# A change to a kernel

A Trainium2 kernel in Tile. Each change is traced through the code before it is run; then its result is given, and at the end why.

## The inputs

From the reference program:

~~~python
D_MODEL = 1024
BATCH = 1
SEQ = 1024
DEPTH = 1
D_RNN = 1024
RNN_BLOCKS = 8
RNN_BLOCK_W = D_RNN // RNN_BLOCKS
CONV_W = 4
LRU_C = 8.0
N_HEADS = 8
QK_NOPE = 128
QK_ROPE = 64
QK_DIM = QK_NOPE + QK_ROPE
V_DIM = 128
Q_LORA = 256
KV_LORA = 256
ROPE_THETA = 10000.0
Q_BLOCK = 128
N_GROUPS = 8
EXPERTS_PER_GROUP = 8
N_EXPERTS = N_GROUPS * EXPERTS_PER_GROUP
TOP_K = 2
D_EXPERT = 256
MOE_BLOCK = 128
EPS = 1e-6
IN_SPLITS = (D_RNN, D_RNN, Q_LORA, KV_LORA, QK_ROPE, D_MODEL, D_MODEL)
D_IN = D_RNN + D_RNN + Q_LORA + KV_LORA + QK_ROPE + D_MODEL + D_MODEL
kernel_name = "hybrid_rglru_mla_hiermoe_block"
~~~

The reference program's inputs, by name, type and shape:

~~~text
x: float32 [1, 1024, 1024]
positions: int32 [1, 1024]
norm1_g: float32 [1, 1024]
w_in: float32 [1, 1024, 4672]
conv_w: float32 [1, 4, 1024]
conv_b: float32 [1, 1024]
lru_wa: float32 [1, 8, 128, 128]
lru_ba: float32 [1, 1024]
lru_wx: float32 [1, 8, 128, 128]
lru_bx: float32 [1, 1024]
lru_lambda: float32 [1, 1024]
w_rnn_o: float32 [1, 1024, 1024]
q_norm_g: float32 [1, 256]
w_uq: float32 [1, 256, 1536]
kv_norm_g: float32 [1, 256]
w_ukv: float32 [1, 256, 2048]
qk_norm_q_g: float32 [1, 192]
qk_norm_k_g: float32 [1, 192]
w_mla_o: float32 [1, 1024, 1024]
w_out: float32 [1, 1024, 1024]
norm2_g: float32 [1, 1024]
router_wg: float32 [1, 1024, 8]
router_bg: float32 [1, 8]
router_we: float32 [1, 1024, 64]
router_be: float32 [1, 64]
exp_w1: float32 [1, 64, 1024, 256]
exp_w3: float32 [1, 64, 1024, 256]
exp_w2: float32 [1, 64, 256, 1024]
~~~

## The kernel

This version passes the check below. Parts that the changes do not touch are left out, as marked.

~~~python
import contextlib
import math
from contextlib import ExitStack
import numpy as np
import concourse.bass as bass
import concourse.tile as tile
from concourse import mybir
from concourse._compat import with_exitstack
F32 = mybir.dt.float32
F32R = mybir.dt.float32r
BF16 = mybir.dt.bfloat16
I32 = mybir.dt.int32
U32 = mybir.dt.uint32
AF = mybir.ActivationFunctionType
ALU = mybir.AluOpType
AX = mybir.AxisListType
PSUM = bass.MemoryType.PSUM
DRAM = bass.MemoryType.DRAM
S = 1024
D = 1024
NB = S // 128
KD = D // 128
H = 8
DN = 128
DR = 64
DQ = DN + DR
DV = 128
LQ = 256
EPS = 1e-6
CQ0 = 2048
NC3 = 576
NG = 8
# ... lines 33 to 39 stand in the diff
RB = 2
JI = 6
def f32v(ap):
    return ap.bitcast(F32)
@with_exitstack
def block_kernel(ctx, tc, x, positions, norm1_g, w_in, conv_w, conv_b, lru_wa, lru_ba, lru_wx,
                 lru_bx, lru_lambda, w_rnn_o, q_norm_g, w_uq, kv_norm_g, w_ukv, qk_norm_q_g,
                 qk_norm_k_g, w_mla_o, w_out, norm2_g, router_wg, router_bg, router_we, router_be,
                 exp_w1, exp_w3, exp_w2, out):
    nc = tc.nc
    x = x[0]
    out = out[0]
    positions = positions[0]
    (norm1_g, w_in, conv_w, conv_b, lru_wa, lru_ba, lru_wx, lru_bx, lru_lambda, w_rnn_o, q_norm_g,
     w_uq, kv_norm_g, w_ukv, qk_norm_q_g, qk_norm_k_g, w_mla_o, w_out, norm2_g, router_wg,
     router_bg, router_we, router_be, exp_w1, exp_w3, exp_w2) = [
        a[0] for a in (norm1_g, w_in, conv_w, conv_b, lru_wa, lru_ba, lru_wx, lru_bx, lru_lambda,
                       w_rnn_o, q_norm_g, w_uq, kv_norm_g, w_ukv, qk_norm_q_g, qk_norm_k_g,
                       w_mla_o, w_out, norm2_g, router_wg, router_bg, router_we, router_be,
                       exp_w1, exp_w3, exp_w2)]
    def pool_of(**kw):
        if kw.get("space") is not DRAM:
# ... lines 62 to 76 left out
    nc.gpsimd.affine_select(out=ident, in_=ident, compare_op=ALU.not_equal, fill=1.0, base=0,
                            pattern=[[-1, 128]], channel_multiplier=1)
    def rsqrt(out_ap, in_ap, n, cnt):
# ... lines 80 to 82 left out
        yi = tiny.tile([128, n], I32, name="rs_i")
        eng.tensor_single_scalar(yi, vh.bitcast(I32), 1, op=ALU.logical_shift_right)
# ... lines 85 to 100 left out
    def mm3(ps, lh, ll, rh, rl, start, stop):
        nc.tensor.matmul(ps, lh, rh, start=start, stop=False)
        nc.tensor.matmul(ps, lh, rl, start=False, stop=False)
        nc.tensor.matmul(ps, ll, rh, start=False, stop=stop)
# ... lines 105 to 112 left out
    def halt():
        while opened:
            opened.pop().release()
# ... lines 116 to 133 left out
    posi = early.tile([8, 128], I32, name="posi")
    g1b = early.tile([128, D], F32, name="g1b")
# ... lines 136 to 143 left out
    HR = DR // 2
# ... lines 145 to 153 left out
        for tb in range(NB):
# ... lines 155 to 183 left out
    def softplus_consts():
# ... lines 185 to 196 left out
        acc = early.tile([128, 8], F32, name="sp_a")
        nc.vector.memset(acc, 1.0 / 19)
        for n in range(8, -1, -1):
            nc.vector.tensor_tensor(acc, acc, t2, op=ALU.mult)
            nc.vector.tensor_scalar(acc, acc, 1.0 / (2 * n + 1), None, op0=ALU.add)
        nc.vector.tensor_tensor(acc, acc, t, op=ALU.mult)
        mx = early.tile([128, 8], F32, name="sp_m")
        nc.vector.tensor_scalar(mx, lamc, -1.0, 0.0, op0=ALU.mult, op1=ALU.max)
        nc.vector.scalar_tensor_tensor(sp8, acc, 2.0, mx, op0=ALU.mult, op1=ALU.add)
# ... lines 206 to 216 left out
    def prod(ps, w, ah, al):
        wh, wl = w
        for k in range(KD):
            for hf in range(2):
                s_ = slice(hf * 512, hf * 512 + 512)
                nc.tensor.matmul(ps[:, s_], wh[:, k], ah[:, k, s_], start=k == 0, stop=False)
            for hf in range(2):
                s_ = slice(hf * 512, hf * 512 + 512)
                nc.tensor.matmul(ps[:, s_], wh[:, k], al[:, k, s_], start=False, stop=False)
            for hf in range(2):
                s_ = slice(hf * 512, hf * 512 + 512)
                nc.tensor.matmul(ps[:, s_], wl[:, k], ah[:, k, s_], start=False, stop=k == KD - 1)
    with pool_of(name="p1", bufs=2) as p1, pool_of(name="p1w", bufs=1) as p1w, \
# ... lines 230 to 234 left out
        def load_x(tb):
            xts[tb] = p1.tile([128, D], F32, name="xt", bufs=XB)
            nc.sync.dma_start(xts[tb], x[tb * 128:(tb + 1) * 128, :])
        def stage_t(tb):
            xt = xts.pop(tb)
            ss = tiny.tile([128, 1], F32, name="ss")
            u = p1.tile([128, D], F32, name="u", bufs=UB)
            nc.scalar.activation(u, xt, AF.Square, accum_out=ss)
            rs = tiny.tile([128, 1], F32, name="rs")
            rsqrt(rs, ss, 1, D)
# ... lines 245 to 276 left out
        def stage_c(tb):
            cn = cns.pop(tb)
# ... lines 279 to 288 left out
        nc.scalar.dma_start(g1b, bcast(norm1_g, D))
# ... lines 290 to 303 left out
        for tb in range(NB):
# ... lines 305 to 320 left out
        ps = p1c.tile([128, 2, 512], F32, name="pc").rearrange("p a b -> p (a b)")
        prod(ps, load_w(w_in_r[:, :, 0:128]), uTh, uTl)
        nc.scalar.activation(xp0[:, 4:], ps, AF.Copy)
# ... lines 324 to 326 left out
        pt = p1t.tile([128, 512], F32, name="tp")
# ... lines 328 to 331 left out
    def product(w_src, ah, al, pps=pps):
        w = load_w(w_src)
        ps = pps.tile([128, S], F32, name="pp")
        prod(ps, w, ah, al)
        return ps
    with pool_of(name="lw", bufs=2) as lw, pool_of(name="lr", bufs=1) as lr:
# ... lines 338 to 340 left out
        def lru_front(i):
            if i:
                px = product(w_in_r[:, :, i * 128:(i + 1) * 128], uTh, uTl)
            py = product(w_in_r[:, :, 1024 + i * 128:1024 + (i + 1) * 128], uTh, uTl)
# ... lines 345 to 348 left out
            nc.scalar.activation(gl, py, AF.Gelu_apprx_tanh)
# ... lines 350 to 360 left out
            for src, shape, nm in ((wg, [128, 2, 128], "wg"), (xc, [128, S], "xc")):
                hi = lw.tile(shape, F32R, name=nm + "h")
                lo = lw.tile(shape, F32R, name=nm + "l")
# ... lines 364 to 367 left out
        def lru_back(i, st):
            gl, (wgh, wgl, xch, xcl), xc = st
            ba, bx = [pch[:, 40 + 8 * j + i:41 + 8 * j + i] for j in range(2)]
            pg = []
            for a in range(2):
                p_ = pps.tile([128, S], F32, name="pp")
                for n, (w_, x_) in enumerate(((wgh, xch), (wgh, xcl), (wgl, xch))):
                    for hf in range(2):
                        s_ = slice(hf * 512, hf * 512 + 512)
                        nc.tensor.matmul(p_[:, s_], w_[:, a], x_[:, s_], start=n == 0,
# ... lines 378 to 406 left out
    def load_act(pool, pools, src, nm):
        ah = pool.tile([128, KD, S], F32R, name=nm + "h")
        al = pool.tile([128, KD, S], F32R, name=nm + "l")
        for k in range(KD):
            raw = pools.tile([128, S], F32, name="gt")
# ... lines 412 to 422 left out
        c0 = 3648 + n * 128 if n < KD else 2624 + (n - KD) * 128
# ... lines 424 to 435 left out
    def tokens_weights(hp, pool, nm_):
        wq = []
        for nm, src, n in (("q", w_uq_r[:, :, hp * 384:hp * 384 + 384], 384),
                           ("kv", w_ukv_r[:, :, hp * 512:hp * 512 + 512], 512)):
            raw = pool.tile([128, 2, n], F32, name=nm_)
            nc.sync.dma_start(raw, src)
            wh = qw.tile([128, 2, n], F32R, name="wh" + nm)
            wl = qw.tile([128, 2, n], F32R, name="wl" + nm)
# ... lines 444 to 446 left out
        pairs[hp] = {"wq": wq}
# ... lines 448 to 472 left out
    slots, raws = [], {}
# ... lines 474 to 489 left out
    with pool_of(name="hd", bufs=2) as hd, \
# ... lines 491 to 498 left out
        nc.gpsimd.affine_select(out=mask[:, S - 128:S], in_=mask[:, S - 128:S],
                                compare_op=ALU.is_ge, fill=-1.0e30, base=0,
                                pattern=[[-1, 128]], channel_multiplier=1)
        def tokens_start(hp):
            pr = pairs[hp]
            vp = vpo if hp % 2 else vpe
# ... lines 505 to 532 left out
        def tokens_end(pr, hf):
            ssq = pr["ssq"][:, hf * 4:hf * 4 + 4]
            nc.vector.tensor_tensor(ssq[:, :, 2:4], ssq[:, :, 2:4],
                                    sspe[:, hf * 4:hf * 4 + 4, None].to_broadcast([128, 4, 2]),
# ... lines 537 to 542 left out
        gpq = gpe[:, 0][:, None, :].to_broadcast([128, 4, DR])
        def head_chain(pr, j, hf, eng=nc.gpsimd):
# ... lines 545 to 548 left out
            eng.tensor_tensor(ks[:, :, j], ks[:, :, j], rk.to_broadcast([128, 4, DN]),
                                    op=ALU.mult)
            kp = tm.tile([128, 4, 2, DR], F32, name="kp", bufs=2)
            for d in range(2):
                eng.tensor_tensor(kp[:, :, d], kro_, rk.to_broadcast([128, 4, DR]),
                                        op=ALU.mult)
            qp = tm.tile([128, 4, 2, DR], F32, name="qp", bufs=2)
            xg = tm.tile([128, 4, DR], F32, name="xg")
            eng.tensor_tensor(xg, qs[:, :, j, DN:DQ], gpq, op=ALU.mult)
            x1, x2_ = xg[:, :, 0:HR], xg[:, :, HR:DR]
            for a, b, sl_, op in ((x1, x2_, slice(0, HR), ALU.subtract),
                                  (x2_, x1, slice(HR, DR), ALU.add)):
# ... lines 561 to 567 left out
        def head_T(pr, j, hf, which):
            if ("t", j) not in pr:
                pr["t", j] = {nm: hd.tile([128, S], F32R, name=nm)
                              for nm in ("qnh", "qnl", "knh", "knl", "qpe", "kph", "kpl")}
# ... lines 572 to 575 left out
            s_ = slice(hf * 512, hf * 512 + 512)
# ... lines 577 to 583 left out
            if which < 2:
                a, b = (("qnh", "qnl"), ("knh", "knl"))[which]
                gcol = pch[:, 64 + which:65 + which]
                nc.scalar.activation(t[a][:, s_], pt, AF.Copy, scale=gcol)
                nc.vector.scalar_tensor_tensor(t[b][:, s_], pt, gcol, f32v(t[a][:, s_]),
                                               op0=ALU.mult, op1=ALU.subtract)
            elif which == 2:
                hi_of(t["qpe"][:, s_], pt)
                lo_of(t["qpe"][64:128, s_], pt[64:128], t["qpe"][64:128, s_], nc.vector)
            else:
                hi_of(t["kph"][:, s_], pt)
                lo_of(t["kpl"][0:64, s_], pt[0:64], t["kph"][0:64, s_], nc.vector)
        Ps = {}
        quads = {}
        def attn_a(h, qb):
# ... lines 599 to 602 left out
            ps = sps.tile([128, S], F32, name="s")
            w = e if e <= 512 else e // 2
            nw = e // w
            psv = ps.rearrange("p (a b) -> p a b", b=512)[:, 0:nw, 0:w]
# ... lines 607 to 624 left out
        def attn_b(h, qb):
            P = Ps.pop((h, qb))
            o0 = (qb % 2) * 128
            for w in range(qb // 4 + 1):
# ... lines 629 to 637 left out
                hi_of(ph_[:, 0:n, o0:o0 + 128], pt[:, 0:n])
                lo_of(pl_[:, 0:n, o0:o0 + 128], pt[:, 0:n], ph_[:, 0:n, o0:o0 + 128], nc.vector)
        def attn_c(h, g):
# ... lines 641 to 644 left out
            for kb in range(last + 1):
                o0 = 128 if kb == last else 0
                ph_, pl_ = quads[h, g, kb // 4]
                mm3(po[:, o0:256], vh[:, kb], vl[:, kb], ph_[:, kb % 4, o0:256],
                    pl_[:, kb % 4, o0:256], kb == 0, kb == last)
# ... lines 650 to 662 left out
        def bg_work(h):
            hp, j = divmod(h, 2)
# ... lines 665 to 679 left out
            if j == 0:
                if hp + 1 < H // 2:
                    tokens_weights(hp + 1, pp, "P")
                transposes(pairs[hp], 1, 0)
                transposes(pairs[hp], 1, 1)
                if hp + 1 < H // 2:
                    pr = pairs[hp + 1]
                    add(0.0, tokens_start, hp + 1)
# ... lines 688 to 691 left out
            elif hp + 1 < H // 2:
                pr = pairs[hp + 1]
# ... lines 694 to 730 left out
        for n in range(len(seq) + LA):
# ... lines 732 to 746 left out
            if n < len(seq):
                while bg and done / total <= mdone:
# ... lines 749 to 751 left out
                    bg.pop(0)
                    f(*a)
                    done += c
    xs_d = dram.tile([S, D], F32, name="xs_d")
    NT_ = NE // 2
    tab_d = dram.tile([128 * NT_, 4], F32, name="tab_d")
    slots, wp0 = slots
    xgp = open_pool(name="xgp", bufs=1)
# ... lines 760 to 765 left out
    def load_wo(pool, k):
        t = pool.tile([128, 2, D], F32R, name=f"wo{k}")
# ... lines 768 to 771 left out
    for h in range(OE, H):
        hi = xgp.tile([128, S], F32R, name=f"x{2 * (h - OE)}")
        lo = xgp.tile([128, S], F32R, name=f"x{2 * (h - OE) + 1}")
# ... lines 775 to 782 left out
    for i in range(KD):
        if i + 2 < KD:
            load_w2(wp0 if (i + 2) % 3 == 0 else wpool, i + 2, raw_())
        w = w2s.pop(i)
# ... lines 787 to 791 left out
        for k in range(KD):
            for a, b in ((0, 0), (0, 1), (1, 0)):
                for hf in range(2):
                    s_ = slice(hf * 512, hf * 512 + 512)
                    nc.tensor.matmul(pb[:, s_], w[:, a, k], oT[k][b][:, s_],
# ... lines 797 to 805 left out
    close_pool(wpool)
    close_pool(wp0)
    rt = open_pool(name="rt", bufs=1, side="right")
    iota512 = const.tile([128, 512], F32, name="cs")
    nc.gpsimd.iota(iota512, pattern=[[1, 512]], base=0, channel_multiplier=0,
                   allow_small_or_imprecise_dtypes=True)
    eid_all = rt.tile([128, NB, 2], F32, name="eid_all")
    gate_all = rt.tile([128, NB, 2], F32, name="gate_all")
    ov_all = rt.tile([128, NB, 2], F32, name="ov_all")
    rst_all = rt.tile([128, NB], F32, name="rst_all")
    jint = rt.tile([128, 1], I32, name="jint")
    jpos = rt.tile([128, NB * 2], F32, name="jpos")
    jrecs = rt.tile([128, NB * 2, 4], F32, name="jrecs")
    tokid = rt.tile([128, NB], F32, name="tokid")
    nc.gpsimd.iota(tokid, pattern=[[128, NB]], base=0, channel_multiplier=1,
                   allow_small_or_imprecise_dtypes=True)
    tri = rt.tile([128, 128], BF16, name="tri")
    nc.gpsimd.memset(tri, 1.0)
    nc.gpsimd.affine_select(out=tri, in_=tri, compare_op=ALU.is_gt, fill=0.0, base=0,
# ... lines 825 to 838 stand in the diff
    nc.gpsimd.memset(tin[:, :, 0:1], BIG)
    nc.gpsimd.memset(tin[:, :, 3:4], BIG)
    nc.gpsimd.tensor_scalar(tokb, tokid, BIG, None, op0=ALU.add)
    nc.sync.dma_start(tab_d.rearrange("(p a) c -> p (a c)", p=128),
                      tin.rearrange("p a c -> p (a c)"))
    g2col = const.tile([128, KD], F32, name="g2col")
    nc.gpsimd.dma_start(g2col, norm2_g.rearrange("(p k) -> p k", k=KD))
# ... lines 846 to 856 stand in the diff
            pool_of(name="r", bufs=2, side="right") as rp, \
            pool_of(name="xps", bufs=2, space=PSUM) as xps, \
            pool_of(name="t2ps", bufs=2, space=PSUM) as t2ps, \
            pool_of(name="rps", bufs=1, space=PSUM) as rps:
        wr = wo.tile([128, KD, 72], F32, name="wr")
        nc.gpsimd.dma_start(wr[:, :, 0:8], router_wg.rearrange("(k p) c -> p k c", p=128))
        nc.gpsimd.dma_start(wr[:, :, 8:72], router_we.rearrange("(k p) c -> p k c", p=128))
        rb = wo.tile([128, 72], F32, name="rb")
        nc.gpsimd.dma_start(rb[:, 0:8], bcast(router_bg, 8))
        nc.gpsimd.dma_start(rb[:, 8:72], bcast(router_be, 64))
# ... lines 867 to 875 stand in the diff
                nc.sync.dma_start(xt, x[tb * 128:tb * 128 + 128, :])
                ms = (xo if tb % 2 else xe).tile([128, 2, KD, 128], F32R, name="ms")
                for kh in range(2):
                    ksl = slice(kh * 4, kh * 4 + 4)
                    src = mg[tb // 2][:, ksl, tb % 2 * 128:tb % 2 * 128 + 128]
                    early_ = tb == 0 and kh == 0
                    with tc.high_priority(offset=tc.tile_snap_priority() - marks["b"] + 1) \
                            if early_ else contextlib.nullcontext():
                        hi_of(ms[:, 0, ksl], src)
                        lo_of(ms[:, 1, ksl], src, ms[:, 0, ksl], nc.vector)
                blk[tb] = xt, ms, xps.tile([128, D], F32, name="px")
            xt, ms, px = blk[tb]
            for k in range(*((0, 2), (2, KD))[half]):
                for a, b in ((0, 0), (0, 1), (1, 0)):
                    for hf in range(2):
                        s_ = slice(hf * 512, hf * 512 + 512)
                        nc.tensor.matmul(px[:, s_], ms[:, a, k], wos[k][:, b, s_],
                                         start=k == 0 and a + b == 0, stop=k == KD - 1 and a == 1)
        def route(tb):
            xt, ms, px = blk.pop(tb)
# ... lines 896 to 903 stand in the diff
            warm(30, tri)
            ss = tiny.tile([128, 2], F32, name="ss")
            for hf in range(2):
                s_ = slice(hf * 512, hf * 512 + 512)
                nc.vector.tensor_tensor(xt[:, s_], xt[:, s_], px[:, s_], op=ALU.add)
                junk = wo.tile([128, 512], BF16, name="junk", bufs=2)
                nc.scalar.activation(junk, xt[:, s_], AF.Square, accum_out=ss[:, hf:hf + 1])
            nc.scalar.dma_start(xs_d[tsl, :], xt)
            nc.scalar.dma_start(out[tsl, :], xt)
            nc.vector.tensor_tensor(ss[:, 0:1], ss[:, 0:1], ss[:, 1:2], op=ALU.add)
            rec = rp.tile([128, 2, 4], F32, name="rec", bufs=4)
            nc.vector.memset(rec, 0.0)
            rst = rst_all[:, tb:tb + 1]
            rsqrt(rst, ss[:, 0:1], 1, D)
            nc.vector.tensor_copy(rec[:, :, 2], rst.to_broadcast([128, 2]))
            nc.vector.tensor_copy(rec[:, :, 0], tokid[:, tb:tb + 1].to_broadcast([128, 2]))
            uT2 = xgp.tile([128, KD, 128], F32, name=f"x{3 + tb % 2}")
            for hf in range(2):
                pt = t2ps.tile([128, 4, 128], F32, name="tp")
# ... lines 923 to 929 left out
            if tb:
                first_tile(*blk["late"])
            if tb == 0:
                nc.gpsimd.tensor_tensor(wr, wr, g2c[:, :, None].to_broadcast([128, KD, 72]),
# ... lines 934 to 937 left out
            lg = rp.tile([128, 72], F32, name="lg")
            nc.vector.scalar_tensor_tensor(lg, pl, rst, rb, op0=ALU.mult, op1=ALU.add)
            gm8 = rp.tile([128, 8], F32, name="gm8")
            gi8 = rp.tile([128, 8], U32, name="gi8")
            nc.vector.max(gm8, lg[:, 0:8])
            nc.vector.max_index(gi8, gm8, lg[:, 0:8])
            gif = rp.tile([128, 1], F32, name="gif")
            nc.vector.tensor_copy(gif, gi8[:, 0:1])
            if tb < NB - 1:
                yield
            last = tb == NB - 1
            pk = pks[:, 0:64]
            ohg = rp.tile([128, 8], F32, name="ohg")
            nc.vector.tensor_scalar(ohg, iota512[:, 0:8], gif, None, op0=ALU.is_equal)
            em = rp.tile([128, 8, 8], F32, name="em")
            nc.vector.tensor_tensor(em, lg[:, 8:72].rearrange("p (g e) -> p g e", g=8),
                                    ohg[:, :, None].to_broadcast([128, 8, 8]), op=ALU.mult)
            ein = rp.tile([128, 8], F32, name="ein")
            nc.vector.reduce_sum(ein, em.rearrange("p g e -> p e g"), axis=AX.X)
            e8 = rp.tile([128, 8], F32, name="e8")
            ei8 = rp.tile([128, 8], U32, name="ei8")
            nc.vector.max(e8, ein)
            nc.vector.max_index(ei8, e8, ein)
            eif = rp.tile([128, 2], F32, name="eif")
            nc.vector.tensor_copy(eif, ei8[:, 0:2])
            eid = eid_all[:, tb]
            nc.vector.scalar_tensor_tensor(eid, gif.to_broadcast([128, 2]), 8.0, eif, op0=ALU.mult,
                                           op1=ALU.add)
            gB = rp.tile([128, 2], F32, name="gB")
# ... lines 967 to 969 left out
            nc.vector.scalar_tensor_tensor(gB, gB, -BIG, tokb[:, tb:tb + 1].to_broadcast([128, 2]),
                                           op0=ALU.mult, op1=ALU.add)
            oh = rp.tile([128, 2, 64], F32, name="oh")
            nc.vector.tensor_tensor(oh, iota512[:, 0:64][:, None, :].to_broadcast([128, 2, 64]),
                                    eid[:, :, None].to_broadcast([128, 2, 64]), op=ALU.is_equal)
            oh64 = rp.tile([128, 64], BF16, name="oh64")
            nc.vector.tensor_tensor(oh64, oh[:, 0], oh[:, 1], op=ALU.add)
            if tb:
                nc.tensor.matmul(pk, ones, acc, start=True, stop=False)
            nc.tensor.matmul(pk, tri, oh64, start=tb == 0, stop=True)
            warm(25, oh64)
            ngm = rp.tile([128, 1], F32, name="ngm")
            nc.vector.tensor_scalar(ngm, gm8[:, 0:1], -1.0, None, op0=ALU.mult)
            ge = rp.tile([128, 8], F32, name="ge")
            gs = rp.tile([128, 1], F32, name="gs")
            nc.scalar.activation(ge, lg[:, 0:8], AF.Exp, bias=ngm, accum_out=gs)
            nem = rp.tile([128, 1], F32, name="nem")
            nc.vector.tensor_scalar(nem, e8[:, 0:1], -1.0, None, op0=ALU.mult)
            ee = rp.tile([128, 2], F32, name="ee")
            nc.scalar.activation(ee, e8[:, 0:2], AF.Exp, bias=nem)
            hi4 = rp.tile([128, 1], F32, name="hi4")
            nc.vector.tensor_scalar(hi4, gif, 4.0, float(64 * NT_ - 4), op0=ALU.is_ge, op1=ALU.mult)
            nc.vector.tensor_tensor(hi4, hi4, gif, op=ALU.add)
            ps_ = rp.tile([128, 2], F32, name="ps_")
            nc.vector.tensor_scalar(ps_, eif, 4.0, hi4, op0=ALU.mult, op1=ALU.add)
            m1 = rp.tile([128, 2, 64], F32, name="m1")
            nc.vector.tensor_tensor(m1, oh, pk[:, None, :].to_broadcast([128, 2, 64]),
                                    op=ALU.mult)
            re = rp.tile([128, 2], F32, name="re")
            nc.vector.reduce_sum(re, m1, axis=AX.X)
            ovf = ov_all[:, tb]
# ... lines 1001 to 1009 stand in the diff
            for j in range(2):
                nc.vector.tensor_tensor(rec[:, j, 3:4], gB[:, j:j + 1], oB[:, 1 - j:2 - j],
                                        op=ALU.min)
            rec0 = rp.tile([128, 2, 4], F32, name="rec0")
            for c in (0, 3):
                nc.vector.tensor_scalar(rec0[:, :, c], rec[:, :, c], -BIG, None, op0=ALU.add)
            den = rp.tile([128, 1], F32, name="den")
            nc.vector.scalar_tensor_tensor(den, ee[:, 0:1], ee[:, 1:2], gs, op0=ALU.add,
                                           op1=ALU.mult)
            nc.vector.reciprocal(den, den)
# ... lines 1020 to 1035 stand in the diff
                sc = nc.gpsimd.indirect_dma_start(
                    out=tab_d, out_offset=bass.IndirectOffsetOnAxis(ap=pos, axis=0),
                    in_=rec[:, j], in_offset=None, bounds_check=128 * NT_ - 1, oob_is_err=False)
# ... lines 1039 to 1044 stand in the diff
                rest = route(tb - 1)
                next(rest)
            product(tb, 1)
            if tb:
                for _ in rest:
                    pass
        for _ in route(NB - 1):
            pass
    close_pool(wop)
    w1_r = exp_w1.rearrange("e (p k) f -> e p k f", k=KD)
    w3_r = exp_w3.rearrange("e (p k) f -> e p k f", k=KD)
    w2_r = exp_w2.rearrange("e (p k) c -> e p k c", k=2)
# ... lines 1057 to 1072 stand in the diff
    st = {}
    nw = [0]
# ... lines 1075 to 1083 stand in the diff
        if c < OE:
            return slots.tile([128, 2048], F32, name=f"c{c}")
        if c < OE + 4:
# ... lines 1087 to 1107 stand in the diff
                for o in others:
                    tc.declare_no_dep(ins.ins, o.ins, reason="their rows differ")
        moved.setdefault(t, []).append(ins)
# ... lines 1111 to 1119 stand in the diff
            pt = ps.tile([128, 4, 128], F32, name=pname)
            for kk in range(4):
                nc.tensor.transpose(pt[:, kk, 0:n], x_r[:, hf * 4 + kk], ident[0:n, 0:n])
            nc.vector.tensor_tensor(
                xT[:, hf * 4:hf * 4 + 4, 0:n], pt[:, :, 0:n],
                g2col[:, hf * 4:hf * 4 + 4, None].to_broadcast([128, 4, n]), op=ALU.mult)
    def select(t):
        xT = rows_("T").rearrange("p (k t) -> p k t", k=KD)
        features(st["xg", t], 128, xT, cps, "c")
        st["xT", t] = xT
    def load(t, srcs):
        for src in srcs:
            for j in range(2):
                c = wchunk()
                nc.sync.dma_start(c, src[expert_of(t, j)].rearrange("p k f -> p (k f)"))
                st.setdefault(("w", t), []).append(c)
    def load_halves(t):
        cs = [wchunk() for j in range(4)]
        st["w", t] += cs
        for hf in range(2):
# ... lines 1140 to 1143 left out
        for s_ in (slice(0, 512), slice(512, 1024)):
            for j, c in enumerate(cs[2:]):
                nc.sync.dma_start(c.rearrange("p (k c) -> p k c", k=2)[:, :, s_],
                                  w2_r[expert_of(t, j), :, :, s_])
    def gated(ph, rst, hs):
        nc.scalar.activation(hs, ph[:, 0:256], AF.Silu, scale=rst)
        nc.vector.scalar_tensor_tensor(hs, ph[:, 256:512], rst, hs, op0=ALU.mult, op1=ALU.mult)
    def gemm1(t):
        xT = st.pop(("xT", t))
        w = st["w", t]
        ph = hps.tile([128, 512], F32, name="ph")
        for wi in range(2):
            for k in range(KD):
                for j in range(2):
                    nc.tensor.matmul(
                        ph[64 * j:64 * j + 64, wi * 256:wi * 256 + 256],
# ... lines 1160 to 1162 left out
        hs = eh.tile([128, 256], F32, name="hs")
        gated(ph, rec_of(t, 2), hs)
        st["hs", t] = hs
    def turn(t):
        hs = st.pop(("hs", t))
        pt = tps2.tile([128, 2, 128], F32, name="pt")
        for kk in range(2):
            nc.tensor.transpose(pt[:, kk], hs.rearrange("t (p k) -> t k p", k=2)[:, kk], ident)
        hT = eh.tile([128, 2, 128], F32, name="hT")
        nc.scalar.activation(hT, pt, AF.Copy)
        st["hT", t] = hT
    def gemm2(t):
        hT = st.pop(("hT", t))
        w2 = st["w", t][4:]
        xo = st["xg", t]
        for hf in range(2):
            py = yps.tile([128, 512], F32, name="py")
            for kk in range(2):
                for j in range(2):
                    o_ = kk * D + hf * 512
                    nc.tensor.matmul(py[64 * j:64 * j + 64], hT[:, kk, 64 * j:64 * j + 64],
                                     w2[j][:, o_:o_ + 512], start=kk == 0, stop=kk == 1)
# ... lines 1185 to 1192 stand in the diff
        ohv = const.tile([128, P2, 64], BF16, name="kro")
        nc.vector.tensor_tensor(ohv, i64, eidf[:, :, None].to_broadcast([128, P2, 64]),
# ... lines 1195 to 1202 stand in the diff
        pt = cps.tile([128, 512], F32, name="c")
        for tb in range(NB):
            for b in range(tb):
                nc.tensor.matmul(pk[:, tb], ones, ohb[:, b], start=b == 0, stop=False)
            nc.tensor.matmul(pk[:, tb], tri, ohb[:, tb], start=tb == 0, stop=True)
        for b in range(NB):
            nc.tensor.matmul(pt[:, 0:64], ones, ohb[:, b], start=b == 0, stop=b == NB - 1)
        m = rows_("T").rearrange("p (a e) -> p a e", e=64)
        m4 = m.rearrange("p (a b) e -> p a b e", b=2)
        for j in range(2):
            nc.vector.tensor_tensor(m4[:, :, j], oh4[:, :, j], pk, op=ALU.mult)
        ro = jt[:, 0:P2]
        nc.vector.reduce_sum(ro, m, axis=AX.X)
        nji = jt[:, 192:256].bitcast(I32)
        nc.vector.tensor_scalar(nji, pt[:, 0:64], 63.0, None, op0=ALU.add)
        nc.vector.tensor_single_scalar(nji, nji, 6, op=ALU.logical_shift_right)
        njf = jt[:, 256:320]
        nc.vector.tensor_copy(njf, nji)
        inc = jt[:, 320:384]
        nc.vector.tensor_tensor_scan(inc, onef, njf, 0.0, op0=ALU.mult, op1=ALU.add)
        nc.vector.tensor_scalar(jint, inc[:, 63:64], -1.0, 0.0, op0=ALU.add, op1=ALU.max)
        nc.vector.tensor_tensor(inc, inc, njf, op=ALU.subtract)
        nc.vector.tensor_tensor(m, ohv, inc[:, None, :].to_broadcast([128, P2, 64]), op=ALU.mult)
        bs = jt[:, 384:384 + P2]
        nc.vector.reduce_sum(bs, m, axis=AX.X)
        nc.vector.scalar_tensor_tensor(ro, bs, 64.0, ro, op0=ALU.mult, op1=ALU.add)
        nc.vector.scalar_tensor_tensor(ro, ovfl, BIG, ro, op0=ALU.mult, op1=ALU.add)
        nc.vector.tensor_scalar(jpos, ro, -BIG, None, op0=ALU.add)
        nc.vector.memset(jrecs, 0.0)
        r4 = jrecs.rearrange("p (a b) c -> p a b c", b=2)
        for j in range(2):
            nc.vector.tensor_scalar(r4[:, :, j, 0], tokid, -BIG, None, op0=ALU.add)
            nc.vector.tensor_copy(r4[:, :, j, 3], rst_all)
        nc.vector.tensor_copy(jrecs[:, :, 1], gate_all.rearrange("p a b -> p (a b)"))
        nc.vector.tensor_copy(jrecs[:, :, 2], eidf)
    def job_rec(jp, ps, op, onm):
        pt = ps.tile([128, 512], F32, name="c")
        for c in range(4):
            oh = op.tile([128, 4, 64], F32, name=onm)
            c4 = slice(c * 4, c * 4 + 4)
            nc.vector.tensor_tensor(oh, iota512[:, 0:64][:, None, :].to_broadcast([128, 4, 64]),
                                    jpos[:, c4][:, :, None].to_broadcast([128, 4, 64]),
                                    op=ALU.is_equal)
            for q in range(4):
                nc.tensor.matmul(pt[0:64, 0:4], oh[:, q], jrecs[:, c * 4 + q],
                                 start=c + q == 0, stop=c + q == 6)
        rec = jp.tile([64, 4], F32, name="jrec")
        nc.vector.tensor_copy(rec, pt[0:64, 0:4])
        nc.vector.tensor_scalar(rec[:, 0:1], rec[:, 0:1], BIG, None, op0=ALU.add)
        ji = jp.tile([64, 2], I32, name="ji")
        nc.vector.tensor_copy(ji[:, 0:1], rec[:, 0:1])
        nc.vector.tensor_copy(ji[:, 1:2], rec[:, 2:3])
# ... lines 1255 to 1266 stand in the diff
            t = wtile()
# ... lines 1268 to 1277 stand in the diff
        ph = ps[1].tile([128, 512], F32, name=pname[1])
        for wi in range(2):
            for k in range(KD):
# ... lines 1281 to 1298 stand in the diff
                o_ = kk * D + hf * 512
# ... lines 1300 to 1311 stand in the diff
    for t in range(NT_):
        if t == 1:
# ... lines 1314 to 1320 stand in the diff
        gather_out(t)
        if t == JI:
            next(job)
        if 3 <= t + 2 < NT_ - 1:
            load(t + 2, (w1_r, w3_r, w2_r))
        elif t + 2 == NT_ - 1:
            load(t + 2, (w1_r,))
            load_halves(t + 2)
        if t in (JI + 2, JI + 3):
            next(job)
# ... lines 1331 to 1341 stand in the diff
    scatter(NT_ - 1)
    for p_ in (cps, yps, tps2, hps, eh, eg, ew):
# ... lines 1344 to 1351 stand in the diff
            rec, ji = job_rec(jb, jps, jb, "joh")
            wn = iter(range(8))
            def wt():
                return jb.tile([128, 2048], F32, name=f"jw{next(wn)}")
            for _ in job_run(rec, ji, jb, wt, (jps, jps, jps, jpy), ("c", "ph", "pt", "py"),
                             jbt.get):
                pass
    halt()
_INS = ["x", "positions", "norm1_g", "w_in", "conv_w", "conv_b", "lru_wa", "lru_ba", "lru_wx",
        "lru_bx", "lru_lambda", "w_rnn_o", "q_norm_g", "w_uq", "kv_norm_g", "w_ukv",
        "qk_norm_q_g", "qk_norm_k_g", "w_mla_o", "w_out", "norm2_g", "router_wg", "router_bg",
        "router_we", "router_be", "exp_w1", "exp_w3", "exp_w2"]
def kernel(**inputs):
    import concourse.bacc as bacc
    from concourse.bass_utils import run_bass_kernel_spmd
    nc = bacc.Bacc("TRN2", target_bir_lowering=False, num_devices=1)
    arrays, args = {}, []
    for name in _INS:
        a = np.ascontiguousarray(inputs[name])
        arrays[f"in_{name}_dram"] = a
        args.append(nc.dram_tensor(f"in_{name}_dram", a.shape, mybir.dt.from_np(a.dtype),
                                   kind="ExternalInput").ap())
    args.append(nc.dram_tensor("out_0_dram", (1, S, D), F32, kind="ExternalOutput").ap())
# ... lines 1375 to 1378 left out
~~~

## The check

Each version is built for the chip and then run in the instruction-level simulator with its race detector on. The run must end, and the outputs must be finite and agree with the reference within bounds. A version can fail by a data race, a semaphore race, a deadlock, NaN or inf, wrong values, a read of memory that it has not written, or a refusal by the build. The simulator fills memory that was never written with NaN and refuses most reads of bytes that still belong to an earlier tile. Tile gives a tile its slot at its first write; tiles of one tag take their slots in the order in which the code first writes them, while other ready work may be reordered; a deadlock over slots is found when the kernel is built.

## Change 1, to the kernel above

~~~diff
--- before.py
+++ after.py
@@ -33,7 +33,7 @@
 NE = 64
 DE = 256
 BIG = 1048576.0
-NW = 19
+NW = 20
 PMS = [6]*10
 JQ = 7
 WB = (1, 2)
@@ -825,14 +825,13 @@
                             pattern=[[1, 128]], channel_multiplier=-1)
     ones = rt.tile([128, 128], BF16, name="ones")
     nc.gpsimd.memset(ones, 1.0)
-    rec_0 = rt.tile([128, 4], F32, name="rec_0")
-    tok_0 = rt.tile([128, 2], I32, name="tok_0")
+    rec_0 = rt.tile([128, 2, 4], F32, name="rec_0")
+    tok_0 = rt.tile([128, 2, 2], I32, name="tok_0")
     nc.gpsimd.memset(rec_0, 0.0)
-    nc.gpsimd.memset(rec_0[:, 0:1], BIG)
-    nc.gpsimd.memset(rec_0[:, 3:4], BIG)
+    nc.gpsimd.memset(rec_0[:, :, 0:4:3], BIG)
     tokb = rt.tile([128, NB], F32, name="tokb")
-    iota0 = rt.tile([128, 128], F32, name="iota0")
-    nc.gpsimd.iota(iota0, pattern=[[NT_, 128]], base=0, channel_multiplier=0,
+    iota0 = rt.tile([128, 256], F32, name="iota0")
+    nc.gpsimd.iota(iota0, pattern=[[1, 2], [NT_, 128]], base=0, channel_multiplier=0,
                    allow_small_or_imprecise_dtypes=True)
     tin = rt.tile([128, NT_, 4], F32, name="tin")
     nc.gpsimd.memset(tin, 0.0)
@@ -846,11 +845,24 @@
     g2c = const.tile([128, KD], F32, name="g2c")
     nc.gpsimd.dma_start(g2c, norm2_g.rearrange("(k p) -> p k", p=128))
     blk = {}
+    ring = {}
+    pools = {}
     def rows_in(xg, at, src=xs_d):
-        return nc.gpsimd.indirect_dma_start(
+        return tc.keep_in_program_order(nc.gpsimd.indirect_dma_start(
             out=xg, out_offset=None, in_=src,
             in_offset=bass.IndirectOffsetOnAxis(ap=at, axis=0),
-            bounds_check=S - 1, oob_is_err=False)
+            bounds_check=S - 1, oob_is_err=False))
+    def rows_(kind):
+        i = ring[kind] = ring.get(kind, -1) + 1
+        if kind == "T":
+            return xgp.tile([128, D], F32, name=f"x{3 + i % 2}")
+        nm = ("x2", "x0", "o0", "o1", "x1")[i % 5]
+        xg = (xgp if nm[0] == "x" else pools["eg"]).tile([128, D], F32, name=nm)
+        if i < 5:
+            m = nc.gpsimd.memset(xg, 0.0)
+            if i > 1:
+                tc.keep_in_program_order(m)
+        return xg
     with pool_of(name="xe", bufs=1, side="right") as xe, \
             pool_of(name="xo", bufs=1, side="right") as xo, \
             pool_of(name="wo", bufs=1, side="right") as wo, \
@@ -867,9 +879,13 @@
         pks = rps.tile([128, 512], F32, name="pk")
         acc = wo.tile([128, 64], BF16, name="acc")
         def first_tile(oh0, rec):
-            for j in range(2):
-                nc.tensor.matmul(pks[:, 128:132], oh0[:, j], rec[:, j], start=j == 0, stop=j == 1)
-            nc.vector.tensor_tensor(rec_0, rec_0, pks[:, 128:132], op=ALU.add)
+            for t in range(2):
+                for j in range(2):
+                    nc.tensor.matmul(pks[:, 128 + 4 * t:132 + 4 * t],
+                                     oh0[:, j, t * 128:t * 128 + 128], rec[:, j], start=j == 0,
+                                     stop=j == 1)
+            r_ = rec_0.rearrange("p t c -> p (t c)")
+            nc.vector.tensor_tensor(r_, r_, pks[:, 128:136], op=ALU.add)
         def product(tb, half):
             if half == 0:
                 xt = xgp.tile([128, D], F32, name=f"x{tb % 3}")
@@ -896,8 +912,7 @@
             tsl = slice(tb * 128, tb * 128 + 128)
             if tb == NB - 1:
                 blk["warm"] = xps.tile([128, D], F32, name="px")
-                blk["xg"] = xgp.tile([128, D], F32, name="x2")
-                nc.gpsimd.memset(blk["xg"], 0.0)
+                blk["xg"] = [rows_("x") for t in range(2)]
             def warm(n, lhsT):
                 for _ in range(n if tb == NB - 1 else 0):
                     nc.tensor.matmul(blk["warm"][0:lhsT.shape[1], 0:128], lhsT, ones, start=True, stop=True)
@@ -1001,9 +1016,9 @@
             nc.vector.tensor_scalar(ovf, re, 64.0, None, op0=ALU.is_ge)
             nc.vector.scalar_tensor_tensor(ps_, re, float(NT_), ps_, op0=ALU.mult, op1=ALU.add)
             nc.vector.scalar_tensor_tensor(ps_, ovf, BIG, ps_, op0=ALU.mult, op1=ALU.add)
-            oh0 = rp.tile([128, 2, 128], F32, name="oh0")
-            nc.vector.tensor_tensor(oh0, iota0[:, None, :].to_broadcast([128, 2, 128]),
-                                    ps_[:, :, None].to_broadcast([128, 2, 128]), op=ALU.is_equal)
+            oh0 = rp.tile([128, 2, 256], F32, name="oh0")
+            nc.vector.tensor_tensor(oh0, iota0[:, None, :].to_broadcast([128, 2, 256]),
+                                    ps_[:, :, None].to_broadcast([128, 2, 256]), op=ALU.is_equal)
             oB = rp.tile([128, 2], F32, name="oB")
             nc.vector.scalar_tensor_tensor(oB, ovf, -BIG, tokb[:, tb:tb + 1].to_broadcast([128, 2]),
                                            op0=ALU.mult, op1=ALU.add)
@@ -1020,16 +1035,6 @@
             nc.vector.tensor_scalar(gate_all[:, tb], ee, den, None, op0=ALU.mult)
             nc.vector.tensor_copy(rec[:, :, 1], gate_all[:, tb])
             nc.vector.tensor_copy(rec0[:, :, 1:3], rec[:, :, 1:3])
-            if tb == NB - 1:
-                first_tile(oh0, rec0)
-                blk["tok"] = nc.vector.tensor_copy(tok_0, rec_0[:, 0:4:3])
-                blk["g0"] = rows_in(blk["xg"], tok_0[:, 0:1])
-                warm(30, oh64)
-            blk["late"] = oh0, rec0
-            if tb == 0:
-                nc.vector.tensor_copy(acc, oh64)
-            else:
-                nc.vector.tensor_tensor(acc, acc, oh64, op=ALU.add)
             for j in range(2):
                 pos = rp.tile([128, 1], I32, name=f"pos{j}", bufs=4)
                 nc.vector.tensor_copy(pos, ps_[:, j:j + 1])
@@ -1039,6 +1044,17 @@
                 for o in blk.setdefault("tab", []):
                     tc.declare_no_dep(sc.ins, o.ins, reason="each pair has a row of its own")
                 blk["tab"].append(sc)
+            if tb == NB - 1:
+                first_tile(oh0, rec0)
+                blk["tok"] = nc.vector.tensor_copy(tok_0, rec_0[:, :, 0:4:3])
+                for t in range(2):
+                    rows_in(blk["xg"][t], tok_0[:, t, 0:1])
+                warm(30, oh64)
+            blk["late"] = oh0, rec0
+            if tb == 0:
+                nc.vector.tensor_copy(acc, oh64)
+            else:
+                nc.vector.tensor_tensor(acc, acc, oh64, op=ALU.add)
         for tb in range(NB):
             product(tb, 0)
             if tb:
@@ -1057,16 +1073,15 @@
     P2 = NB * 2
     ew = open_pool(name="ew", bufs=1)
     eg = open_pool(name="eg", bufs=1)
+    pools["eg"] = eg
     eh = open_pool(name="eh", bufs=2)
     hps = open_pool(name="hps", bufs=2, space=PSUM)
     tps2 = open_pool(name="tps2", bufs=1, space=PSUM)
     yps = open_pool(name="yps", bufs=2, space=PSUM)
     cps = open_pool(name="cps", bufs=3, space=PSUM)
-    onef = eg.tile([128, 64], F32, name="onef")
-    nc.gpsimd.memset(onef, 1.0)
     rec_all = eg.tile([128, NT_, 4], F32, name="rec_all")
-    nc.gpsimd.dma_start(rec_all.rearrange("p a c -> p (a c)"),
-                      tab_d.rearrange("(p a) c -> p (a c)", p=128))
+    tc.keep_in_program_order(nc.gpsimd.dma_start(rec_all.rearrange("p a c -> p (a c)"),
+                                                 tab_d.rearrange("(p a) c -> p (a c)", p=128)))
     toki = eg.tile([128, 2, NT_], I32, name="toki")
     for j in range(2):
         nc.vector.tensor_copy(toki[:, j], rec_all[:, :, 3 * j])
@@ -1075,9 +1090,9 @@
     def expert_of(t, j):
         return (t % 4 + 4 * j) * 8 + t // 4
     def rec_of(t, c):
-        return rec_0[:, c:c + 1] if t == 0 else rec_all[:, t, c:c + 1]
+        return rec_0[:, t, c:c + 1] if t < 2 else rec_all[:, t, c:c + 1]
     def tok_of(t, j=0):
-        return tok_0[:, j:j + 1] if t == 0 else toki[:, j, t:t + 1]
+        return tok_0[:, t, j:j + 1] if t < 2 else toki[:, j, t:t + 1]
     def wchunk():
         c = nw[0] % NW
         nw[0] += 1
@@ -1087,21 +1102,9 @@
             return mrg.tile([128, 2048], F32, name=f"m{c - OE}")
         return ew.tile([128, 2048], F32, name=f"w{c}")
     moved = {}
-    ring = {}
-    def rows_(kind):
-        i = ring[kind] = ring.get(kind, -1) + 1
-        if kind == "T":
-            return xgp.tile([128, D], F32, name=f"x{3 + i % 2}")
-        i = (i + 1) % 6
-        if 1 <= i <= 3:
-            return eg.tile([128, D], F32, name=f"o{i}")
-        return xgp.tile([128, D], F32, name=f"x{(2, 0, 1)[i % 3]}")
     def gather(t):
-        xg = rows_("x")
-        if t < 6:
-            nc.gpsimd.memset(xg, 0.0)
-        rows_in(xg, tok_of(t))
-        st["xg", t] = xg
+        st["xg", t] = rows_("x")
+        rows_in(st["xg", t], tok_of(t))
     def unordered(ins, t):
         for t2, others in moved.items():
             if (t - t2) % 4:
@@ -1111,9 +1114,9 @@
     def gather_out(t):
         unordered(rows_in(st["xg", t], tok_of(t, 1), out), t)
     def scatter(t):
-        unordered(nc.gpsimd.indirect_dma_start(
+        unordered(tc.keep_in_program_order(nc.gpsimd.indirect_dma_start(
             out=out, out_offset=bass.IndirectOffsetOnAxis(ap=tok_of(t), axis=0),
-            in_=st.pop(("xg", t)), in_offset=None, bounds_check=S - 1, oob_is_err=False), t)
+            in_=st.pop(("xg", t)), in_offset=None, bounds_check=S - 1, oob_is_err=False)), t)
     def features(xg, n, xT, ps, pname):
         x_r = xg[0:n].rearrange("t (p k) -> t k p", k=KD)
         for hf in range(2):
@@ -1185,8 +1188,9 @@
             s_ = slice(hf * 512, hf * 512 + 512)
             nc.vector.scalar_tensor_tensor(xo[:, s_], py, rec_of(t, 1), xo[:, s_],
                                            op0=ALU.mult, op1=ALU.add)
+    pin = tc.keep_in_program_order
     def job_table():
-        ov = eg
+        scr = rows_("x")
         eidf = eid_all.rearrange("p a b -> p (a b)")
         ovfl = ov_all.rearrange("p a b -> p (a b)")
         i64 = iota512[:, 0:64][:, None, :].to_broadcast([128, P2, 64])
@@ -1195,8 +1199,10 @@
                                 op=ALU.is_equal)
         nc.vector.tensor_tensor(ohv, ohv, ovfl[:, :, None].to_broadcast([128, P2, 64]),
                                 op=ALU.mult)
-        ohb = ov.tile([128, NB, 64], BF16, name="ohb")
-        jt = ov.tile([128, 512], F32, name="jt")
+        jt = scr[:, 0:512]
+        ohb = scr[:, 512:768].bitcast(BF16).rearrange("p (a e) -> p a e", a=NB)
+        onef = scr[:, 768:832]
+        nc.vector.memset(onef, 1.0)
         oh4 = ohv.rearrange("p (a b) e -> p a b e", b=2)
         nc.vector.tensor_tensor(ohb, oh4[:, :, 0], oh4[:, :, 1], op=ALU.add)
         pk = cps.tile([128, NB, 64], F32, name="c")
@@ -1255,12 +1261,11 @@
         return rec, ji
     def job_move(ji, t, to_sb):
         at = bass.IndirectOffsetOnAxis(ap=ji[:, 0:1], axis=0)
-        if to_sb:
-            return nc.gpsimd.indirect_dma_start(out=t, out_offset=None, in_=out, in_offset=at,
-                                                bounds_check=S - 1, oob_is_err=False)
-        return nc.gpsimd.indirect_dma_start(out=out, out_offset=at, in_=t, in_offset=None,
-                                            bounds_check=S - 1, oob_is_err=False)
-    def job_run(rec, ji, jp, wtile, ps, pname, rows):
+        i, o = (None, at) if to_sb else (at, None)
+        return pin(nc.gpsimd.indirect_dma_start(out=t if to_sb else out, out_offset=i,
+                                                in_=out if to_sb else t, in_offset=o,
+                                                bounds_check=S - 1, oob_is_err=False))
+    def job_run(rec, ji, hp, wtile, ps, pname, rows):
         e = nc.sync.value_load(ji[0:1, 1:2], min_val=0, max_val=NE - 1)
         wts = []
         for src in (w1_r, w3_r, w2_r):
@@ -1268,10 +1273,10 @@
             nc.sync.dma_start(t, src[bass.ds(e, 1)].rearrange("o p k f -> p (o k f)"))
             wts.append(t)
         jx = rows("x")[0:64]
-        nc.gpsimd.indirect_dma_start(
+        pin(nc.gpsimd.indirect_dma_start(
             out=jx, out_offset=None, in_=xs_d,
             in_offset=bass.IndirectOffsetOnAxis(ap=ji[:, 0:1], axis=0),
-            bounds_check=S - 1, oob_is_err=False)
+            bounds_check=S - 1, oob_is_err=False))
         yield
         uT = rows("T").rearrange("p (k t) -> p k t", k=KD)
         features(jx, 64, uT, ps[0], pname[0])
@@ -1281,18 +1286,15 @@
                 nc.tensor.matmul(ph[0:64, wi * 256:wi * 256 + 256], uT[:, k, 0:64],
                                  wts[wi][:, k * 256:k * 256 + 256], start=k == 0,
                                  stop=k == KD - 1)
-        hs = jp.tile([64, 256], F32, name="jhs")
+        hs = hp.tile([128, 256], F32, name="hs")[0:64]
         gated(ph[0:64], rec[:, 3:4], hs)
         yield
         pt = ps[2].tile([128, 2, 128], F32, name=pname[2])
         for kk in range(2):
             nc.tensor.transpose(pt[:, kk, 0:64], hs.rearrange("t (p k) -> t k p", k=2)[:, kk],
                                 ident[0:64, 0:64])
-        hT = jp.tile([128, 2, 64], F32, name="jhT")
+        hT = hp.tile([128, 2, 128], F32, name="hT")[:, :, 0:64]
         nc.scalar.activation(hT, pt[:, :, 0:64], AF.Copy)
-        yield
-        jo = jx
-        job_move(ji, jo, True)
         for hf in range(2):
             py = ps[3].tile([128, 512], F32, name=pname[3])
             for kk in range(2):
@@ -1300,12 +1302,15 @@
                 nc.tensor.matmul(py[0:64], hT[:, kk], wts[2][:, o_:o_ + 512], start=kk == 0,
                                  stop=kk == 1)
             s_ = slice(hf * 512, hf * 512 + 512)
-            nc.vector.scalar_tensor_tensor(jo[:, s_], py[0:64], rec[:, 1:2], jo[:, s_],
-                                           op0=ALU.mult, op1=ALU.add)
+            nc.vector.tensor_scalar(jx[:, s_], py[0:64], rec[:, 1:2], None, op0=ALU.mult)
+        yield
+        jo = rows("xo" if rows != rows_ else "x")[0:64]
+        job_move(ji, jo, True)
+        nc.vector.tensor_tensor(jo, jo, jx, op=ALU.add)
         job_move(ji, jo, False)
         yield
-    st["xg", 0] = blk["xg"]
-    gather(1)
+    for t in range(2):
+        st["xg", t] = blk["xg"][t]
     for t in range(3):
         load(t, (w1_r, w3_r, w2_r))
     select(0)
@@ -1314,7 +1319,7 @@
             with tc.issue_after(blk["tok"].ins):
                 job_table()
             jrec, ji = job_rec(eg, cps, const, "kro")
-            job = job_run(jrec, ji, eg, wchunk, (cps, hps, tps2, yps), ("c", "ph", "pt", "py"),
+            job = job_run(jrec, ji, eh, wchunk, (cps, hps, tps2, yps), ("c", "ph", "pt", "py"),
                           rows_)
         if t + 2 < NT_:
             gather(t + 2)
@@ -1331,11 +1336,11 @@
         gemm1(t)
         if t + 1 < NT_:
             select(t + 1)
-        if t:
-            turn(t - 1)
-            gemm2(t - 1)
-            scatter(t - 1)
-        if t == JI + 4:
+        for u in ((0,) if t == 0 else (t - 1,) if t > 1 else ()):
+            turn(u)
+            gemm2(u)
+            scatter(u)
+        if t == JI + 3:
             next(job)
     turn(NT_ - 1)
     gemm2(NT_ - 1)
@@ -1344,8 +1349,10 @@
         close_pool(p_)
     with pool_of(name="jb", bufs=1) as jb, pool_of(name="jps", bufs=1, space=PSUM) as jps, \
             pool_of(name="jpy", bufs=2, space=PSUM) as jpy:
-        jbt = {n: jb.tile([128, D], F32, name="j" + n) for n in ("x", "T")}
-        nc.gpsimd.memset(jbt["x"], 0.0)
+        jbt = {n: jb.tile([128, D], F32, name="j" + n) for n in ("x", "T", "xo")}
+        for n in ("x", "xo"):
+            nc.gpsimd.memset(jbt[n], 0.0)
+        pin = lambda i: i
         nj = nc.values_load(jint[0:1, 0:1], min_val=0, max_val=NE + 32)
         with tc.For_i(0, nj) as it:
             nc.vector.tensor_scalar(jpos, jpos, -64.0, None, op0=ALU.add)
~~~

### Trace

1. The diff, in order.
 - `NW` 19→20: a weight chunk `w19`.
 - `rec_0` [128,2,4], `tok_0` [128,2,2], `iota0` 256 columns, one strided memset.
 - `ring`, `pools`, `rows_` move ahead of the routing; five row buffers x2, x0, o0, o1, x1; `rows_in` pinned.
 - `first_tile` fills two records in `pks[:, 128:136]`.
 - `route(7)` takes two row tiles; `oh0` doubles.
 - The late block moves behind the table scatters.
 - `onef` leaves `eg`; the `rec_all` DMA is pinned; `rec_of` and `tok_of` use `rec_0` and `tok_0` for t<2.
 - `job_table` uses a ring buffer for `jt`, `ohb`, `onef`.
 - `job_run` shares tags `hs`, `hT` in `eh`, takes a separate `jo`, and is stepped differently.
 - Tile 0 turns and scatters in iteration 0; `jbt` gains `xo`; `pin` becomes identity for the tail loop.

2. Records. Do the one-hots select the right rows? The pattern `[[1, 2], [NT_, 128]]` gives t + 32p at column 128t+p. `ps_` is 4*e + (g, or g+2044 for g>=4) + 32*rank. Group 0, e 0, rank 5 gives 160, column 5 of t=0; group 1 gives 161, column 133, so t=1. Group 4 gives 2048, p=64. An overflow adds BIG and matches nothing. Each matmul takes 128 columns of `oh0`, and `rec_0` flattens to 8 columns against `pks[:, 128:136]`. `0:4:3` names columns 0 and 3, which start at BIG, and `rec0` adds token minus BIG. The values are right.

3. PSUM. Does the second `start` lose the first sum? Both matmuls of t=0 are issued before t=1 starts, and the Trainium skill (PSUM page) says that `first_mm` clears bits and not data. The completed sum at 128:132 survives. The definition of `pl` is in left-out lines, so whether it touches 132:136 cannot be seen.

4. First ring trips. i=0 is x2 (last used by tb=5) and i=1 is x0 (tb=6). `route(6)` is exhausted before `route(7)` starts, so x0's readers precede in code. i=2 is o0 at t=0, after `pools["eg"] = eg`. At t=1, i=3 is o1 for `job_table` and i=4 is x1. All five are memset on their first turn, so skipped rows hold no NaN. The o1 memset is full width, hence unwritten `jt` columns are zero.

5. Later trips. Does any row tile wait on a release behind it in the pinned order?
 - t=2: gather(4), i=5, x2; scatter(0) came at t=0.
 - t=3: gather(5), x0; scatter(1) at t=2.
 - t=4: gather(6), o0; scatter(2) at t=3.
 - t=5: gather(7), o1; `job_table` ended at t=1.
 - t=6: gather(8), i=9, x1; scatter(3) at t=4. The job's `jx`, i=10, x2; scatter(4) at t=5.
 - t=7: gather(9), x0; scatter(5) at t=6.
 - t=8: gather(10), o0; t=9: gather(11), o1.
 - end of t=9: `jo`, i=14, x1; scatter(8) came just before.
 - t=10: gather(12), x2; `jx` was last read in the addition at the end of t=9.
 - From there each holder's last use came at least one iteration before, up to gather(31) at t=29.
 Every release is earlier in code. No cycle.

6. Scratch contents. `ohb` is 256 fp32 words = 512 bf16 = 8*64. `jt` reaches column 400 of 512, `onef` is 768:832, written before the scan. When gather(7) leaves padding rows alone, they hold small floats, int bits that read as subnormals, and bf16 pairs of 0 or 1: all finite, and the scatter skips those rows.

7. Tag `hs`, two slots. hs6 A, hs7 B, the job's at t=8 A, then hs8 needs B, which `turn(7)` frees later in code. Is that a cycle? `turn(7)` needs hs7, the single `pt` slot and an `hT` slot; none depends on gated(8), so it is ready work and may go ahead. The job's slot is freed at t=9 before hs9. For `hT`, hT7 then the job's then hT8 go through two slots with consumers in order. The scheduler has a way through.

8. Weight ring. Tiles 0..7 use chunks 0..47, the job 48..50, tiles 8 and 9 use 51..62, and tile 10 uses 63..68. Chunk 68 shares slot 8 with 48, whose reader is the job step of t=8; chunk 70 shares with 50, read by the job at t=9. Those readers do not need tile 10 or 11, so the loads merely wait.

9. Job stepping. Four yields, and four calls: t=6, 8, 9, and the end of 9. `pin` and `rows_` are closures read at call time, so the tail loop sees the identity. `rows != rows_` gives `"xo"` there, present in `jbt` and memset. `jx` gets `py` times the gate, `jo` gets `out` rows, then the sum: same arithmetic as before, with at most one PSUM tensor per Vector instruction.

10. DRAM order. `job_move` is not in `moved`, so no dependency is waived for it. But gather_out(9) has read `out` before the job's update, and scatter(9) writes afterwards. A token whose overflowed expert is the job's and whose other expert is in tile 9 (groups 1 and 5, e=2) would lose the job's share. Before, the job ended at t=10 and the same window lay over tile 10, groups 2 and 6. The first job is the lowest overflowing expert; whether it lies in group 1 or 5 depends on the data, which is not printed. This stays open, as possible only.

11. Order of the early gathers. `rows_in` of tiles 0 and 1 follows the last table scatter, and the pinned `rec_all` DMA follows them. Its data dependency is on scatters already ahead. `out` is written by `route` before gather_out(0) and (1), tracked on `out`. Scatter(0) at t=0 only moves before gather_out(1), a different group.

12. Space. In `eg`: minus 4096 (a row buffer), 1024 (`ohb`), 2048 (`jt`), 1024 (`jhs`), 512 (`jhT`), 256 (`onef`) = 8960 bytes freed. Added: 8192 for `w19`, 512 for `iota0`, 24 for the records = 8728. The expert phase does not grow in raw bytes. In routing, `oh0` adds 2*1024 bytes plus 536; that total cannot be formed from the printed lines. The tail adds 4096 after `ew` closed.

13. Weighing. No fault certain on every schedule appears. The riskiest new access is the job's read-modify-write of `out` at the end of t=9, ordered by kept dependencies but inside tile 9's window; next come the unprinted `pl` columns and the routing space. The ring and slot counts close by the scatters of step 5. The forecast is a pass with moderate confidence, wrong values being the main alternative.

Verdict before the run: it passes the check (chance of passing: 69 in 100).

### Result

The version passed the check.

## Why change 1 passed

A near version deadlocked:

~~~text
DeadlockException: Deadlock detected!
Tile o0_12025 (needed by I-12028, InstDMACopy from kernel.py::851) is waiting for a slot of tag 'o0' (without tag= or offset=, a tile's tag is its name) of pool 'eg' (bufs=1); all of that tag's slots are held by o0_11619.
Tile o1_12113 (needed by I-12116, InstDMACopy from kernel.py::851) is waiting for a slot of tag 'o1' (without tag= or offset=, a tile's tag is its name) of pool 'eg' (bufs=1); all of that tag's slots are held by o1_11740.
[cut]
~~~

From that version to this one:

~~~diff
--- before.py
+++ after.py
@@ -1341,5 +1341,5 @@
             gemm2(u)
             scatter(u)
-        if t == JI + 4:
+        if t == JI + 3:
             next(job)
     turn(NT_ - 1)
~~~

The risky place is the job's last step, where `jo` takes a row tile while `jx` is still live, because `nc.vector.tensor_tensor(jo, jo, jx, op=ALU.add)` reads both. `rows_` rotates over `("x2", "x0", "o0", "o1", "x1")`, and `jx` is number 10, so it is x2. With `if t == JI + 3`, the step runs at the end of t=9 after gathers up to tile 11, so `jo` is number 14, x1. The holder of x1 was tile 8, whose scatter comes just before it. Tile 12 then takes x2 as number 15, after the addition has released `jx`.

With `JI + 4`, gather(12) takes number 14, and `jo` becomes number 15, x2. Its first write waits for `jx`'s slot, which only the addition behind that write can free. `job_move` is not in `moved`, so its accesses to `out` keep their dependencies, and later scatters, which write `out`, wait too. The message fits: the gathers for tiles 14 (o0) and 15 (o1) wait on slots that tiles 10 and 11 hold, whose scatters stand behind it. The x2 wait itself is likely in the cut part.

That a tile gets its slot at its first write is stated in the check. That the slot stays held until the tile's last use fits the build's message together with the code's ring.

On a chip. No chip run of this version is shown, and a pass in the simulator leaves that open.

The trace in hindsight. The forecast was right. Step 5 decided it: it gave `jx` number 10 on x2 and `jo` number 14 on x1, and saw gather(12) take x2 only after the addition. One number in step 12 is short: the tail adds 4608 bytes and not 4096, since `hT` of [128, 2, 128] in `jb` takes 512 more than `jhT` of [128, 2, 64] did. The pass settles the slot questions of steps 5, 7 and 8, and shows that the routing space fits. The lost update of step 10 did not show on this input and stays data-dependent; other inputs were not run. Step 3 left the unprinted `pl` open, and step 12's routing total could not be formed.

To carry over. When a step that takes a tile from a rotating ring moves between iterations, recount its ring number and check that it does not land on the slot of a tile which that same step still reads, above all when its first write is pinned in program order.
